# A change to a kernel

A Trainium2 kernel in Tile. Each change is traced through the code before it is run; then its result is given, and at the end why.

## The inputs

From the reference program:

~~~python
D_MODEL = 1024
BATCH = 1
SEQ = 256
DEPTH = 2
N_MIXERS = 2
N_RET_LAYERS = (DEPTH + 1) // 2
N_MLA_LAYERS = DEPTH // 2
MIX_WIDTH = D_MODEL
MEM_LEN = 256
MEM_HEADS = 4
MEM_HEAD_DIM = 64
MEM_WIDTH = MEM_HEADS * MEM_HEAD_DIM
TOK_WIDTH = MIX_WIDTH - MEM_WIDTH
RET_HEADS = 6
RET_DK = 128
RET_DV = TOK_WIDTH // RET_HEADS
RET_CHUNK = 128
RET_IN = 4 * TOK_WIDTH + MEM_WIDTH
MLA_HEADS = 6
MLA_NOPE = 64
MLA_ROPE = 32
MLA_DV = TOK_WIDTH // MLA_HEADS
MLA_Q_RANK = 256
MLA_KV_RANK = 128
MLA_IN = MLA_Q_RANK + MLA_KV_RANK + MLA_ROPE + MEM_WIDTH
MLA_SCALE = (MLA_NOPE + MLA_ROPE) ** -0.5
Q_BLOCK = 128
D_FF = 2816
FFN_RES_WEIGHT = 0.5
ROPE_THETA = 10000.0
NORM_EPS = 1e-6
kernel_name = "hybrid_retention_mla_memory_macaron_encoder"
_drawn_inputs = setup_inputs
def setup_inputs(seed: int = 0) -> dict:
    key = jax.random.key(seed)
    ks = jax.random.split(key, 17)
    f32 = jnp.float32
    def w(k, shape, fan_in):
        return jax.random.normal(k, shape, f32) * (fan_in ** -0.5)
    def gain(k, shape):
        return 1.0 + 0.02 * jax.random.normal(k, shape, f32)
    x = jax.random.normal(ks[0], (BATCH, SEQ, D_MODEL), f32)
    mem = jax.random.normal(ks[1], (BATCH, MEM_LEN, D_MODEL), f32)
    offsets = jax.random.randint(ks[2], (BATCH, 1), 0, 1024, dtype=jnp.int32)
    positions = (offsets + jnp.arange(SEQ, dtype=jnp.int32)[None, :]).astype(jnp.int32)
    base_decay = jnp.log(1.0 - 2.0 ** (-5.0 - jnp.arange(RET_HEADS, dtype=f32)))
    ret_log_decay = base_decay[None, None, :] * (1.0 + 0.05 * jax.random.normal(ks[10], (N_RET_LAYERS, 2, RET_HEADS), f32))
    return {
        "x": x,
        "mem": mem,
        "positions": positions,
        "norm_gains": gain(ks[3], (DEPTH, 6, D_MODEL)),
        "ffn_w_gu": w(ks[4], (DEPTH, 2, D_MODEL, 2 * D_FF), D_MODEL),
        "ffn_w_down": w(ks[5], (DEPTH, 2, D_FF, D_MODEL), D_FF),
        "w_o": w(ks[6], (DEPTH, MIX_WIDTH, D_MODEL), MIX_WIDTH),
        "mem_norm": gain(ks[7], (D_MODEL,)),
        "mem_w_kv": w(ks[8], (DEPTH, D_MODEL, 2 * MEM_WIDTH), D_MODEL),
        "ret_w_in": w(ks[9], (N_RET_LAYERS, D_MODEL, RET_IN), D_MODEL),
        "ret_log_decay": ret_log_decay,
        "ret_head_norm": gain(ks[11], (N_RET_LAYERS, RET_HEADS, RET_DV)),
        "mla_w_in": w(ks[12], (N_MLA_LAYERS, D_MODEL, MLA_IN), D_MODEL),
        "mla_q_norm": gain(ks[13], (N_MLA_LAYERS, MLA_Q_RANK)),
        "mla_kv_norm": gain(ks[14], (N_MLA_LAYERS, MLA_KV_RANK)),
        "mla_w_uq": w(ks[15], (N_MLA_LAYERS, MLA_Q_RANK, MLA_HEADS * (MLA_NOPE + MLA_ROPE)), MLA_Q_RANK),
        "mla_w_ukv": w(ks[16], (N_MLA_LAYERS, MLA_KV_RANK, MLA_HEADS * (MLA_NOPE + MLA_DV)), MLA_KV_RANK),
    }
def setup_inputs(seed=0):
    import zlib
    import numpy as np
    out = dict(_drawn_inputs(seed))
    spreads = {}
    factors = {'mem_norm': 7.669, 'ret_head_norm': 9.759, 'mla_q_norm': 5.77, 'mla_kv_norm': 3.926}
    for name, (base, spread) in spreads.items():
        noise = np.random.default_rng([zlib.crc32(name.encode()), seed]).standard_normal(out[name].shape)
        drawn = base * np.exp(spread * noise) if base else spread * noise
        out[name] = __import__('jax').numpy.asarray(drawn.astype(out[name].dtype))
    for name, factor in factors.items():
        out[name] = (out[name] * factor).astype(out[name].dtype)
    return out
~~~

## The kernel

This version passes the check below. Parts that the changes do not touch are left out, as marked.

~~~python
import math
from contextlib import ExitStack
import concourse.bass as bass
import concourse.tile as tile
from concourse import mybir
from concourse.masks import make_identity
from concourse._compat import with_exitstack
F32 = mybir.dt.float32
BF16 = mybir.dt.bfloat16
F32R = mybir.dt.float32r
I32 = mybir.dt.int32
AF = mybir.ActivationFunctionType
ALU = mybir.AluOpType
AX = mybir.AxisListType
P = 128
DM = 1024
KB = DM // P
FF = 2816
FC = 256
NFC = FF // FC
EPS = 1e-6
RH = 6
MH = 4
TWO_PI = 2.0 * math.pi
@with_exitstack
def kernel_body(ctx, tc, x, mem, positions, norm_gains, ffn_w_gu, ffn_w_down, w_o,
# ... lines 27 to 29 left out
    V, S, G, T = nc.vector, nc.scalar, nc.gpsimd, nc.tensor
    const = ctx.enter_context(tc.tile_pool(name="const", bufs=1))
    wp = ctx.enter_context(tc.tile_pool(name="wp", bufs=9))
    zp = ctx.enter_context(tc.tile_pool(name="zp", bufs=4))
    wk = ctx.enter_context(tc.tile_pool(name="wk", bufs=2))
    sm = ctx.enter_context(tc.tile_pool(name="sm", bufs=3))
    ps = ctx.enter_context(tc.tile_pool(name="ps", bufs=8, space=bass.MemoryType.PSUM))
    ctx.enter_context(tc.manual_schedule(engines={mybir.EngineType.PE}))
    def t2(name, n=512, dt=F32):
        return wk.tile([P, n], dt, name=name, tag="t2", bufs=7)
    def k1(name, n=256, dt=F32):
        return wk.tile([P, n], dt, name=name, tag="k1", bufs=13)
    def esm(name):
        return wk.tile([P, 512], F32, name=name, tag="e", bufs=5)
    def bank():
        return ps.tile([P, 512], F32, name="bank", tag="bank")
    def raw_tile():
        return wp.tile([P, 1024], F32, name="raw", tag="raw", bufs=5)
    def bcast(dst, src):
        nc.sync.dma_start(out=dst, in_=src.partition_broadcast(P))
    def gain_tile(src, tag):
        g = wk.tile([P, DM], F32, name=tag, tag=tag, bufs=1)
        bcast(g, src)
        return g
    def split(src, hi, lo):
        S.copy(out=hi, in_=src)
        V.tensor_tensor(out=lo, in0=src, in1=hi.bitcast(F32), op=ALU.subtract)
    def weights(src, cols):
        raw = raw_tile()
        dst = raw[:, :cols]
        if len(src.shape) == 3:
            dst = dst.rearrange("p (k n) -> p k n", k=src.shape[1])
        if len(src.shape) == 4:
            dst = dst.rearrange("p (k h n) -> p k h n", k=src.shape[1], h=src.shape[2])
            for k in range(src.shape[1]):
                nc.sync.dma_start(out=dst[:, k], in_=src[:, k])
        else:
            nc.sync.dma_start(out=dst, in_=src)
        wh = wp.tile([P, 1024], F32R, name="wh", tag="wh")
        wl = wp.tile([P, 1024], F32R, name="wl", tag="wl")
        split(raw[:, :cols], wh[:, :cols], wl[:, :cols])
        return wh, wl
    def mm3(dst, ah, al, bh, bl, start, stop):
        T.matmul(out=dst, lhsT=ah, rhs=bh, start=start, stop=False)
        T.matmul(out=dst, lhsT=ah, rhs=bl, start=False, stop=False)
        T.matmul(out=dst, lhsT=al, rhs=bh, start=False, stop=stop)
    def rsqrt(dst, src):
        G.tensor_tensor(out=dst, in0=src, in1=nhalf.broadcast_to(list(src.shape)), op=ALU.pow)
    def rstd_of(halves, scale, eps, tag):
        ss = sm.tile([P, 2], F32, name="ss", tag="ss")
        for i, h in enumerate(halves):
            junk = wk.tile([P, 512], BF16, name="junk", tag="junk", bufs=1)
            S.activation(out=junk[:, :h.shape[1]], in_=h, func=AF.Square, scale=scale,
                         accum_out=ss[:, i:i + 1])
        ms = sm.tile([P, 1], F32, name="ms", tag="ms")
        if len(halves) == 2:
            V.scalar_tensor_tensor(out=ms, in0=ss[:, 0:1], scalar=eps, in1=ss[:, 1:2],
                                   op0=ALU.add, op1=ALU.add)
        else:
            V.tensor_scalar(out=ms, in0=ss[:, 0:1], scalar1=eps, scalar2=None, op0=ALU.add)
        r = sm.tile([P, 1], F32, name=tag, tag=tag)
        rsqrt(r, ms)
        return r
    def transposes(srcs):
        tp = bank()
        for j, s in enumerate(srcs):
            T.transpose(out=tp[:s.shape[1], j * P:(j + 1) * P], in_=s, identity=ident)
        return tp
    def transposed(srcs, dsth, dstl):
        v = transposes(srcs)[:, :len(srcs) * P]
        split(v, dsth, dstl)
    def ztile():
        zh = zp.tile([P, KB * P], F32R, name="zh", tag="zh")
        zl = zp.tile([P, KB * P], F32R, name="zl", tag="zl")
        return zh, zl
    class Z:
        pass
    def halves(a):
        return [a[:, 0:512], a[:, 512:1024]]
    def pre(t, gain):
        z = Z()
        parts = []
        for i in range(2):
            p = t2("z")
            V.tensor_tensor(out=p, in0=halves(xt[t])[i], in1=halves(gain)[i], op=ALU.mult)
            parts.append(p)
        def put():
            z.h, z.l = ztile()
            for i in range(2):
                transposed([parts[i][:, j * P:(j + 1) * P] for j in range(4)], halves(z.h)[i], halves(z.l)[i])
            z.r = rstd_of(halves(xt[t]), 1.0 / 32.0, EPS, "rstd")
        z.put = put
        return z
    def post(t, accs, gain, half, next_gain):
        ys = []
        for i in range(2):
            y = t2("y")
            V.tensor_tensor(out=y, in0=accs[i], in1=halves(gain)[i], op=ALU.mult)
            ys.append(y)
        r = rstd_of(accs, 1.0 / 16.0 if half else 1.0 / 32.0, (4.0 if half else 1.0) * EPS, "prs")
        for i in range(2):
            xx = halves(xt[t])[i]
            V.scalar_tensor_tensor(out=xx, in0=ys[i], scalar=r, in1=xx, op0=ALU.mult, op1=ALU.add)
            if next_gain is None:
                nc.sync.dma_start(out=out[0, t * P:(t + 1) * P, i * 512:(i + 1) * 512], in_=xx)
        return None if next_gain is None else pre(t, next_gain)
    def ffn(l, j, zs, gains, extra=(), first=False):
        wgu, wd = ffn_w_gu[l, j], ffn_w_down[l, j]
        gu_w, d_w, act, at = {}, {}, {}, {}
        accs = [[None, None], [None, None]]
        extra = dict(extra)
        def load_gu(c):
            gu_w[c] = [weights(wgu[2 * u * P:(2 * u + 2) * P, :]
                               .rearrange("(k p) (h f) -> p k h f", p=P, h=2)[:, :, :, c * FC:(c + 1) * FC],
                               1024) for u in range(KB // 2)]
        def load_d(c):
            d_w[c] = [weights(wd[c * FC + b * P:c * FC + (b + 1) * P, :], 1024) for b in range(2)]
        def gu(t, c, part=None):
            z = zs[t]
            if c not in gu_w:
                load_gu(c)
            if part != 1:
                act[t, c] = bank()
            p = act[t, c]
            for k in range(KB) if part is None else range(part * 4, part * 4 + 4):
                wh, wl = gu_w[c][k // 2]
                n = slice((k % 2) * 512, (k % 2 + 1) * 512)
                m = slice(k * P, (k + 1) * P)
                mm3(p, z.h[:, m], z.l[:, m], wh[:, n], wl[:, n], k == 0, k == KB - 1)
            if part == 0:
                return
            s = k1("s")
            S.activation(out=s, in_=p[:, 0:FC], func=AF.Silu, scale=z.r)
            a = k1("a")
            V.scalar_tensor_tensor(out=a, in0=p[:, FC:2 * FC], scalar=z.r, in1=s,
                                   op0=ALU.mult, op1=ALU.mult)
            act[t, c] = a
        def tr(t, c):
            a = act.pop((t, c))
            ah, al = k1("ah", FC, F32R), k1("al", FC, F32R)
            transposed([a[:, 0:P], a[:, P:2 * P]], ah, al)
            at[t, c] = ah, al
        def down(t, c, hs=(0, 1)):
            if c not in d_w:
                load_d(c)
            ah, al = at[t, c]
            for i in hs:
                if c == 0:
                    accs[t][i] = bank()
                for b in range(2):
                    wh, wl = d_w[c][b]
                    n = slice(i * 512, (i + 1) * 512)
                    m = slice(b * P, (b + 1) * P)
                    mm3(accs[t][i], ah[:, m], al[:, m], wh[:, n], wl[:, n],
                        c == 0 and b == 0, c == NFC - 1 and b == 1)
        C = NFC - 1
        if first:
            gu(0, 0)
            zs[1].put()
            gu(1, 0, 0)
            tr(0, 0)
            gu(1, 0, 1)
            c0 = 1
            down(0, 0)
            tr(1, 0)
        else:
            gu(0, 0)
            gu(0, 1, 0)
# ... lines 198 to 233 left out
        gu(1, C, 1)
        z0 = post(0, accs[0], gain_post, True, next_gain)
        down(1, C - 1, (0,))
        tr(1, C)
        down(1, C - 1, (1,))
        down(1, C, (0,))
        if z0:
            z0.put()
        down(1, C, (1,))
        z1 = post(1, accs[1], gain_post, True, next_gain)
        return [z0, z1]
    class OutProj:
        def __init__(self, l, cs, order):
            self.l, self.cs, self.order, self.w = l, cs, order, {}
            self.accs = [None, None]
            self.done = [0, 0]
        def __call__(self, t, n=1, last=False, mid=None):
            blks = self.order[self.done[t]:self.done[t] + n]
            for k in blks:
# ... lines 253 to 267 left out
    class Mem:
        def __init__(self, l):
            self.l = l
        def load(self, mt):
            if mt == 0:
                self.gain = raw_tile()
# ... lines 274 to 284 left out
            self.parts = parts
        def put(self, mt):
            for i in range(2):
                tp = transposes([self.parts[i][:, j * P:(j + 1) * P] for j in range(4)])
                sub = lambda a: a.rearrange("p (j m) -> p j m", j=4)[:, :, mt * P:(mt + 1) * P]
                split(tp.rearrange("p (j m) -> p j m", j=4), sub(self.T[i][0]), sub(self.T[i][1]))
        def keys(self):
            self.w = [weights(mem_w_kv[self.l, 2 * u * P:(2 * u + 2) * P, :]
                              .rearrange("(k p) n -> p k n", p=P), 1024) for u in range(4)]
            self.mkT = wk.tile([P, 2, 256], F32, name="mkT", tag="mkT", bufs=1)
            p = bank()
            for b in range(2):
                for k in range(KB):
                    wh, wl = self.w[k // 2]
                    n = slice((k % 2) * 512 + b * P, (k % 2) * 512 + (b + 1) * P)
                    m = slice((k % 4) * 256, (k % 4 + 1) * 256)
                    th, tl = self.T[k // 4]
                    mm3(p[:, b * 256:(b + 1) * 256], wh[:, n], wl[:, n], th[:, m], tl[:, m],
                        k == 0, k == KB - 1)
            S.copy(out=self.mkT.rearrange("p b m -> p (b m)"), in_=p)
        def values(self):
            self.mv = wk.tile([P, 2, 256], F32, name="mv", tag="mvv", bufs=1)
            p = bank()
            for mt in range(2):
                for k in range(KB):
                    wh, wl = self.w[k // 2]
                    n = slice((k % 2) * 512 + 256, (k % 2) * 512 + 512)
                    m = slice((k % 4) * 256 + mt * P, (k % 4) * 256 + (mt + 1) * P)
                    th, tl = self.T[k // 4]
                    mm3(p[:, mt * 256:(mt + 1) * 256], th[:, m], tl[:, m], wh[:, n], wl[:, n],
                        k == 0, k == KB - 1)
            S.copy(out=self.mv.rearrange("p b m -> p (b m)"), in_=p)
    def put_T(o, cs, blk):
        for t in range(2):
            m = slice(blk * P, (blk + 1) * P)
            split(o[:, t * P:(t + 1) * P], cs[t][0][:, m], cs[t][1][:, m])
    class Head:
        def __init__(self, scale, q, k, v, rows, done):
            self.scale, self.q, self.k, self.v, self.rows, self.done = scale, q, k, v, rows, done
        def scores(self):
            sc = bank()
            for t in range(2):
                T.matmul(out=sc[:, t * 256:(t + 1) * 256], lhsT=self.q(t), rhs=self.k(), start=True, stop=True)
            v = sc.rearrange("p (n m) -> p n m", n=2)
            nb = sm.tile([P, 2], F32, name="nb", tag="nb")
            V.tensor_reduce(out=nb, in_=v, axis=AX.X, op=ALU.max)
            V.tensor_scalar(out=nb, in0=nb, scalar1=-self.scale, scalar2=None, op0=ALU.mult)
            e = self.e = esm("e")
            su = sm.tile([P, 2], F32, name="su", tag="su")
            for i in range(2):
                S.activation(out=e[:, i * 256:(i + 1) * 256], in_=v[:, i, :], func=AF.Exp, scale=self.scale,
                             bias=nb[:, i:i + 1], accum_out=su[:, i:i + 1])
            rs = sm.tile([P, 2], F32, name="rs", tag="rs")
            V.reciprocal(out=rs, in_=su)
            for i in range(2):
                V.tensor_scalar(out=e[:, i * 256:(i + 1) * 256], in0=e[:, i * 256:(i + 1) * 256],
                                scalar1=rs[:, i:i + 1], scalar2=None, op0=ALU.mult)
        def trans(self):
            tp = transposes([self.e[:, (t * 2 + m) * P:(t * 2 + m + 1) * P] for m in range(2) for t in range(2)])
            self.pT = esm("pT")
            S.copy(out=self.pT, in_=tp)
        def values(self):
            o, rows = self.done[0](), self.rows
            for m in range(2):
                T.matmul(out=o[rows, 0:256], lhsT=self.v(m), rhs=self.pT[:, m * 256:(m + 1) * 256],
                         start=m == 0, stop=m == 1)
            self.done[1](o)
    def mem_heads(mem_kv, qmT, cs):
        res = []
        for pr in range(2):
            hold = []
            def get(hold=hold):
                if not hold:
                    hold.append(bank())
                return hold[0]
            for hh in range(2):
                rows = slice(hh * 64, (hh + 1) * 64)
                res.append(Head(
                    64 ** -0.5,
                    lambda t, rows=rows, pr=pr: qmT[rows, pr, t * P:(t + 1) * P],
                    lambda rows=rows, pr=pr: mem_kv.mkT[rows, pr, :],
                    lambda m, c=(2 * pr + hh) * 64: mem_kv.mv[:, m, c:c + 64],
                    rows,
                    (get, (lambda o, pr=pr: put_T(o, cs, 6 + pr)) if hh else (lambda o: None))))
        return res
    def qm_tile():
        return wk.tile([P, 2, 256], F32, name="qmT", tag="qmT", bufs=1)
    def qm_put(qm, t, qmT):
        tp = transposes([qm[:, 0:P], qm[:, P:2 * P]])
        S.copy(out=qmT[:, :, t * P:(t + 1) * P], in_=tp[:, 0:256].rearrange("p (b q) -> p b q", b=2))
    def project(z, units, width, c0=0):
        p = bank()
        for k in range(KB):
            wh, wl, off = units[k]
            m = slice(k * P, (k + 1) * P)
            n = slice(off + c0, off + c0 + width)
            mm3(p[:, :width], z.h[:, m], z.l[:, m], wh[:, n], wl[:, n], k == 0, k == KB - 1)
        return p
    NI = 64 + 16
    def rope_angles():
        posi = sm.tile([P, 2], I32, name="posi", tag="posi", bufs=1)
        nc.sync.dma_start(out=posi, in_=positions.rearrange("o (t p) -> p (o t)", p=P))
        posf = sm.tile([P, 2], F32, name="posf", tag="posf", bufs=1)
        V.tensor_copy(out=posf, in_=posi)
# ... lines 389 to 412 left out
    def rope_tables(rr):
        v = rr.rearrange("p (w t n) -> p w t n", w=2, t=2)
        for t in range(2):
            for tabs, n0, n in ((rtab, 0, 64), (mtab, 64, 16)):
                tab = const.tile([P, 2, 2 * n], F32, name=f"tab{n}_{t}")
                S.activation(out=tab[:, :, n:2 * n], in_=v[:, :, t, n0:n0 + n], func=AF.Sin)
                V.tensor_copy(out=tab[:, 0, 0:n], in_=tab[:, 0, n:2 * n])
                V.tensor_scalar(out=tab[:, 1, 0:n], in0=tab[:, 1, n:2 * n], scalar1=-1.0, scalar2=None, op0=ALU.mult)
                tabs.append(tab)
    def rope(src, dst, heads, half, tab, tmp):
        c = tab[:, 0, :].unsqueeze(1).broadcast_to([P, heads, 2 * half])
        s0 = tab[:, 1, 0:half].unsqueeze(1).broadcast_to([P, heads, half])
        s1 = tab[:, 1, half:2 * half].unsqueeze(1).broadcast_to([P, heads, half])
        V.tensor_tensor(out=tmp[:, :, 0:half], in0=src[:, :, half:2 * half], in1=s0, op=ALU.mult)
        V.tensor_tensor(out=tmp[:, :, half:2 * half], in0=src[:, :, 0:half], in1=s1, op=ALU.mult)
        V.tensor_tensor(out=dst, in0=src, in1=c, op=ALU.mult)
        V.tensor_tensor(out=dst, in0=dst, in1=tmp, op=ALU.add)
    def heads_view(a, h):
        return a.rearrange("p (h d) -> p h d", h=h)
    def retention(zs, mkv, gains):
        w = ret_w_in[0]
        units = {}
        def load(key):
            if key in units:
                return units[key]
            kind, g = key
            res = []
            for u in range(4):
                rows = w[2 * u * P:(2 * u + 2) * P, :]
                if kind == "qm":
                    wh, wl = weights(rows[:, 3072:3328].rearrange("(k p) n -> p k n", p=P), 512)
                    width = 256
                else:
                    base = 0 if kind == "qk" else 1536
                    wh, wl = weights(rows[:, base:base + 1536].rearrange("(k p) (h f) -> p k h f", p=P, h=2)
                                     [:, :, :, g * 256:(g + 1) * 256], 1024)
                    width = 512
                res += [(wh, wl, 0), (wh, wl, width)]
            units[key] = res
            return res
        vs, gs, qkT, qr_, pTs, ypair, yns = {}, {}, {}, {}, {}, {}, {}
        cs = [None, None]
        def qk(g, t):
            p = project(zs[t], load(("qk", g)), 512)
            q = t2("qk")
            S.activation(out=q, in_=p, func=AF.Copy, scale=zs[t].r)
            qr, tmp = t2("qr"), t2("tmp")
            rope(heads_view(q, 4), heads_view(qr, 4), 4, 64, rtab[t], heads_view(tmp, 4))
            qr_[g, t] = qr
        def qk_put(g, t):
            if t == 0:
                qkT[g] = wk.tile([P, 4, 256], F32, name="qkT", tag="A", bufs=2)
            tp = transposes([qr_[g, t][:, j * P:(j + 1) * P] for j in range(4)])
            S.copy(out=qkT[g][:, :, t * P:(t + 1) * P], in_=heads_view(tp, 4))
        def vg(g, t):
# ... lines 468 to 472 left out
            rh = sm.tile([P, 1], F32, name="rh", tag="rh")
# ... lines 474 to 482 left out
        def distances():
            di = t2("di", 3 * P, I32)
            G.iota(out=di, pattern=[[1, 3 * P]], base=-P, channel_multiplier=-1)
            d = raw_tile()
            V.tensor_copy(out=d[:, 0:3 * P], in_=di)
            V.tensor_scalar(out=d[:, 384:512], in0=d[:, P:2 * P], scalar1=0.0, scalar2=None, op0=ALU.max)
            V.tensor_scalar(out=d[:, 512:640], in0=d[:, P:2 * P], scalar1=-1.0, scalar2=0.0, op0=ALU.mult, op1=ALU.max)
            dist.append(d)
        def decay(h):
            d = dist[0]
            dec = wk.tile([P, 3 * P], F32, name="dec", tag="dec", bufs=2)
            arg = dec[:, P:2 * P]
            V.tensor_scalar(out=arg, in0=d[:, 512:640], scalar1=lgb[:, RH + h:RH + h + 1], scalar2=None, op0=ALU.mult)
            V.scalar_tensor_tensor(out=arg, in0=d[:, 384:512], scalar=lgb[:, h:h + 1], in1=arg,
                                   op0=ALU.mult, op1=ALU.add)
            S.activation(out=dec[:, 0:P], in_=d[:, 0:P], func=AF.Exp, scale=nlgb[:, h:h + 1])
            S.activation(out=dec[:, 2 * P:3 * P], in_=d[:, 2 * P:3 * P], func=AF.Exp, scale=lgb[:, h:h + 1])
            S.activation(out=arg, in_=arg, func=AF.Exp)
            return dec
        def scores(g):
            for hh in range(2):
                dec = decay(2 * g + hh)
                sc = bank()
                for s in range(2):
                    T.matmul(out=sc[:, s * 256:(s + 1) * 256], lhsT=qkT[g][:, 2 + hh, s * P:(s + 1) * P],
                             rhs=qkT[g][:, hh, :], start=True, stop=True)
                pT = esm("pTr")
                for s in range(2):
                    V.scalar_tensor_tensor(out=pT[:, s * 256:(s + 1) * 256], in0=sc[:, s * 256:(s + 1) * 256],
                                           scalar=P ** -0.5, in1=dec[:, P - s * P:3 * P - s * P],
                                           op0=ALU.mult, op1=ALU.mult)
                pTs[g, hh] = pT
        def values(g):
            yp = bank()
            for hh in range(2):
                for t in range(2):
                    for s in range(2):
                        T.matmul(out=yp[:, t * 256 + hh * P:t * 256 + (hh + 1) * P],
                                 lhsT=pTs[g, hh][:, s * 256 + t * P:s * 256 + (t + 1) * P],
                                 rhs=vs[g, s][:, hh * P:(hh + 1) * P], start=s == 0, stop=s == 1)
            for t in range(2):
                mv_ = sm.tile([P, 2, 2], F32, name="mv", tag="mv")
                for hh in range(2):
                    st = sm.tile([P, 6], F32, name="st", tag="st")
                    V.bn_stats(out=st, in_=yp[:, t * 256 + hh * P:t * 256 + (hh + 1) * P])
                    V.bn_aggr(out=mv_[:, hh, :], in_=st)
                ve = sm.tile([P, 2], F32, name="ve", tag="ve")
                V.tensor_scalar(out=ve, in0=mv_[:, :, 1], scalar1=EPS, scalar2=None, op0=ALU.add)
                rs = sm.tile([P, 2], F32, name="lrs", tag="lrs")
                rsqrt(rs, ve)
                nm = sm.tile([P, 2], F32, name="nm", tag="nm")
                V.scalar_tensor_tensor(out=nm, in0=mv_[:, :, 0], scalar=-1.0, in1=rs, op0=ALU.mult, op1=ALU.mult)
                yn = k1("yn")
                for hh in range(2):
                    S.activation(out=yn[:, hh * P:(hh + 1) * P],
                                 in_=yp[:, t * 256 + hh * P:t * 256 + (hh + 1) * P],
                                 func=AF.Identity, scale=rs[:, hh:hh + 1], bias=nm[:, hh:hh + 1])
                V.tensor_tensor(out=yn, in0=yn, in1=gs[g, t], op=ALU.mult)
                yns[g, t] = yn
        def y_put(g, t):
            sl = slice(g * 256, (g + 1) * 256)
            yn = yns[g, t]
            transposed([yn[:, 0:P], yn[:, P:2 * P]], cs[t][0][:, sl], cs[t][1][:, sl])
        qms = {}
        def qm(t):
            p = project(zs[t], load(("qm", 0)), 256)
            qms[t] = k1("qm")
            S.activation(out=qms[t], in_=p[:, 0:256], func=AF.Copy, scale=zs[t].r)
# ... lines 551 to 561 left out
        M = mem_heads(mkv, qmT, cs)
# ... lines 563 to 599 left out
        W = OutProj(0, cs, [0, 1, 6, 7, 2, 3, 4, 5])
# ... lines 601 to 613 left out
        z0 = post(0, W.accs[0], gain_post, False, next_gain)
# ... lines 615 to 619 left out
    def mla(zs, mkv, gains):
        NQ = 416
        SC = 96 ** -0.5
        gc = wk.tile([P, 384], F32, name="gc", tag="dec", bufs=2)
        bcast(gc[:, 0:256], mla_q_norm[0])
        bcast(gc[:, 256:384], mla_kv_norm[0])
        qT = wk.tile([P, RH, 256], F32, name="mqT", tag="A", bufs=2)
        kT = wk.tile([P, RH, 256], F32, name="mkTT", tag="A", bufs=2)
        units, uq, ukv = [], [], []
        lats, qms, cTs, krs = {}, {}, {}, {}
        vv, qs_, ks_ = {}, {}, {}
        cs = [None, None]
        def lat(t):
            if not units:
                for k in range(KB):
                    wh, wl = weights(mla_w_in[0, k * P:(k + 1) * P, :], 672)
                    units.append((wh, wl, 0))
            p = project(zs[t], units, NQ)
            la = lats[t] = t2("lat", NQ)
            S.activation(out=la, in_=p[:, :NQ], func=AF.Copy, scale=zs[t].r)
            cn = t2("cn", 384)
            for a, b, sc, tag in ((0, 256, 1.0 / 16.0, "rq"), (256, 384, 128 ** -0.5, "rkv")):
                r = rstd_of([la[:, a:b]], sc, EPS, tag)
                V.scalar_tensor_tensor(out=cn[:, a:b], in0=la[:, a:b], scalar=r, in1=gc[:, a:b],
                                       op0=ALU.mult, op1=ALU.mult)
            kr = krs[t] = wk.tile([P, 32], F32, name="kr", tag="kr", bufs=2)
            krt = wk.tile([P, 96], F32, name="krt", tag="krt", bufs=2)
            rope(heads_view(la[:, 384:416], 1), heads_view(kr, 1), 1, 16, mtab[t], heads_view(krt[:, 0:32], 1))
            lats[t] = cn
        def lat_put(t):
            cTs[t] = [k1("cT", 256, F32R) for _ in range(4)]
            cn = lats[t]
            transposed([cn[:, j * P:(j + 1) * P] for j in range(2)], cTs[t][0], cTs[t][1])
            transposed([cn[:, 256:384]], cTs[t][2][:, 0:P], cTs[t][3][:, 0:P])
        def qm(t):
            p = project(zs[t], units, 256, NQ)
            qms[t] = k1("qm")
            S.activation(out=qms[t], in_=p[:, 0:256], func=AF.Copy, scale=zs[t].r)
        def up_q(t, i):
            if not uq:
                uq.extend(weights(mla_w_uq[0, k * P:(k + 1) * P, :], 576) for k in range(2))
            p = bank()
            for k in range(2):
                wh, wl = uq[k]
                m = slice(k * P, (k + 1) * P)
                n = slice(i * 288, (i + 1) * 288)
                mm3(p[:, :288], cTs[t][0][:, m], cTs[t][1][:, m], wh[:, n], wl[:, n], k == 0, k == 1)
            qs = qs_[t, i] = wk.tile([P, 3, 96], F32, name="qs", tag="s2", bufs=2)
            S.copy(out=qs, in_=heads_view(p[:, :288], 3))
            tmp = wk.tile([P, 96], F32, name="krt", tag="krt", bufs=2)
            rope(qs[:, :, 64:96], qs[:, :, 64:96], 3, 16, mtab[t], heads_view(tmp, 3))
        def q_put(t, i):
            tp = transposes([qs_[t, i][:, j, :] for j in range(3)])
            S.copy(out=qT[0:96, 3 * i:3 * i + 3, t * P:(t + 1) * P], in_=heads_view(tp[0:96, 0:384], 3))
        def up_kv(t, i):
            if not ukv:
                ukv.extend(weights(mla_w_ukv[0, :, j * 576:(j + 1) * 576], 576) for j in range(2))
            p = bank()
            n0 = i * 384
            for a, b in ((n0, min(n0 + 384, 576)), (max(n0, 576), n0 + 384)):
                if a < b:
                    wh, wl = ukv[a // 576]
                    c = a % 576
                    mm3(p[:, a - n0:b - n0], cTs[t][2][:, 0:P], cTs[t][3][:, 0:P], wh[:, c:c + b - a],
                        wl[:, c:c + b - a], True, True)
            pv = heads_view(p[:, 0:384], 2)
            ks = ks_[t, i] = wk.tile([P, 2, 96], F32, name="ks", tag="s2", bufs=2)
            S.copy(out=ks[:, :, 0:64], in_=pv[:, :, 0:64])
            V.tensor_copy(out=ks[:, :, 64:96], in_=krs[t].unsqueeze(1).broadcast_to([P, 2, 32]))
            vv[t, i] = k1("v")
            S.copy(out=heads_view(vv[t, i], 2), in_=pv[:, :, 64:192])
        def k_put(t, i):
            tp = transposes([ks_[t, i][:, j, :] for j in range(2)])
            S.copy(out=kT[0:96, 2 * i:2 * i + 2, t * P:(t + 1) * P], in_=heads_view(tp[0:96, 0:256], 2))
        mkv.keys()
        mkv.values()
        lat(0)
        qm(0)
        zs[1].put()
        qmT = qm_tile()
        qm_put(qms[0], 0, qmT)
        lat(1)
        lat_put(0)
        qm(1)
        up_q(0, 0)
        up_q(0, 1)
        qm_put(qms[1], 1, qmT)
        cs[:] = [ztile(), ztile()]
        M = mem_heads(mkv, qmT, cs)
        up_kv(0, 0)
        q_put(0, 0)
        lat_put(1)
        M[0].scores()
        up_kv(0, 1)
        q_put(0, 1)
        k_put(0, 0)
        up_q(1, 0)
        up_kv(0, 2)
        k_put(0, 1)
        M[1].scores()
        up_q(1, 1)
        q_put(1, 0)
        k_put(0, 2)
        M[0].trans()
        up_kv(1, 0)
        q_put(1, 1)
        M[2].scores()
        up_kv(1, 1)
        gain_post, next_gain = gains()
        k_put(1, 0)
        M[1].trans()
        M[0].values()
        up_kv(1, 2)
        k_put(1, 1)
        M[3].scores()
        M[1].values()
        M[2].trans()
        k_put(1, 2)
        def head(h):
            return Head(SC, lambda t: qT[0:96, h, t * P:(t + 1) * P], lambda: kT[0:96, h, :],
                        lambda m: vv[m, h // 2][:, (h % 2) * P:(h % 2 + 1) * P], slice(0, P),
                        (bank, lambda o: put_T(o, cs, h)))
        H = M + [head(h) for h in range(RH)]
        W = OutProj(1, cs, [6, 7, 0, 1, 2, 3, 4, 5])
        for i in range(4, 10):
            H[i].scores()
            if i >= 6:
                W(0, 1)
            H[i - 1].trans()
            H[i - 2].values()
        W(0, 1)
        W(1, 2)
        H[9].trans()
        H[8].values()
        W(0, 1)
        W(1, 1)
        H[9].values()
        W(1, 1)
        W(0, 2, True)
        z0 = post(0, W.accs[0], gain_post, False, next_gain)
        W(1, 2)
        W(1, 2, True, z0.put)
        z1 = post(1, W.accs[1], gain_post, False, next_gain)
        return [z0, z1]
    ident = const.tile([P, P], F32, name="ident")
    nhalf = const.tile([P, 1], F32, name="nhalf")
    xt = [const.tile([P, DM], F32, name=f"x{t}") for t in range(2)]
    for t in range(2):
        for i in range(2):
            nc.sync.dma_start(out=halves(xt[t])[i], in_=x[0, t * P:(t + 1) * P, i * 512:(i + 1) * 512])
        if t == 0:
            g0 = gain_tile(norm_gains[0, 0], "gpre")
    make_identity(nc, ident)
    V.memset(nhalf, -0.5)
    S.activation(out=sm.tile([P, 1], F32, name="warm", tag="ms"), in_=nhalf, func=AF.Silu)
    def gpre(l, j):
        return gain_tile(norm_gains[l, j], "gpre")
    def gpost(l, j):
        return gain_tile(norm_gains[l, j], "gpost")
    zs = [pre(0, g0), pre(1, g0)]
    lgb = const.tile([P, 2 * RH], F32, name="lgb")
    nlgb = const.tile([P, RH], F32, name="nlgb")
    mtab, rtab = [], []
    angles = []
    def tables():
        angles.append(rope_angles())
    def tables2():
        rope_tables(angles.pop())
        bcast(lgb, ret_log_decay[0].rearrange("a h -> (a h)"))
        V.tensor_scalar(out=nlgb, in0=lgb[:, RH:2 * RH], scalar1=-1.0, scalar2=None, op0=ALU.mult)
    def mem_extra(m):
        def first():
            m.load(0)
        def second():
            m.put(0)
            m.load(1)
        def third():
            m.put(1)
        return {6: first, 7: second, 8: third}
    zs[0].put()
    m0 = Mem(0)
    zs = ffn(0, 0, zs, lambda: (gpost(0, 1), gpre(0, 2)), {3: tables, 4: tables2, **mem_extra(m0)}, first=True)
    zs = retention(zs, m0, lambda: (gpost(0, 3), gpre(0, 4)))
    zs = ffn(0, 1, zs, lambda: (gpost(0, 5), gpre(1, 0)))
    m1 = Mem(1)
    zs = ffn(1, 0, zs, lambda: (gpost(1, 1), gpre(1, 2)), mem_extra(m1))
    zs = mla(zs, m1, lambda: (gpost(1, 3), gpre(1, 4)))
    ffn(1, 1, zs, lambda: (gpost(1, 5), None))
_INS = ['x', 'mem', 'positions', 'norm_gains', 'ffn_w_gu', 'ffn_w_down', 'w_o', 'mem_norm', 'mem_w_kv',
        'ret_w_in', 'ret_log_decay', 'ret_head_norm', 'mla_w_in', 'mla_q_norm', 'mla_kv_norm',
        'mla_w_uq', 'mla_w_ukv']
_OUTS = [((1, 256, 1024), 'float32')]
def kernel(**inputs):
# ... lines 813 to 819 left out
    ins = {name: _np.ascontiguousarray(inputs[name]) for name in _INS}
    def inv(dim):
        e = _np.arange(0, dim, 2, dtype=_np.float32) / _np.float32(dim)
        return _np.float32(1.0) / _np.power(_np.float32(10000.0), e)
    ins["inv_freq"] = _np.concatenate([inv(128), inv(32)]).astype(_np.float32)
    for name, a in ins.items():
        arrays[f"in_{name}_dram"] = a
        args.append(nc.dram_tensor(f"in_{name}_dram", a.shape, _mybir.dt.from_np(a.dtype), kind="ExternalInput").ap())
    for i, (shape, dtype) in enumerate(_OUTS):
        dt = _mybir.dt.from_np(_np.dtype(dtype))
        args.append(nc.dram_tensor(f"out_{i}_dram", shape, dt, kind="ExternalOutput").ap())
# ... lines 831 to 836 left out
~~~

## The check

Each version is built for the chip and then run in the instruction-level simulator with its race detector on. The run must end, and the outputs must be finite and agree with the reference within bounds. A version can fail by a data race, a semaphore race, a deadlock, NaN or inf, wrong values, a read of memory that it has not written, or a refusal by the build. The simulator fills memory that was never written with NaN and refuses most reads of bytes that still belong to an earlier tile. Tile gives a tile its slot at its first write; tiles of one tag take their slots in the order in which the code first writes them, while other ready work may be reordered; a deadlock over slots is found when the kernel is built. The race detector takes semaphore waits and drains, with what follows from them, as order. Queue order serves between TensorE's matmuls and transposes, except in the row-tile case below; on another engine it does not order a compute instruction's write after an earlier compute instruction's read, whatever the distance. It also counts as data races, when nothing orders them, two engines on one PSUM bank and 32-partition quadrant, reads included; two matmuls from different row tiles of one tiling mode into one bank and quadrant; and two Pool instructions in which different Q7 cores both read or both write the same 16 partitions, the cores being counted from each operand's start partition. A wait on an engine's compute instruction covers its earlier compute instructions. Most reads of SBUF or PSUM bytes last written under another tensor's name are refused, padding included.

## Change 1, to the kernel above

~~~diff
--- before.py
+++ after.py
@@ -1,5 +1,5 @@
 import math
-from contextlib import ExitStack
+from contextlib import ExitStack, nullcontext
 import concourse.bass as bass
 import concourse.tile as tile
 from concourse import mybir
@@ -54,7 +54,7 @@
     def split(src, hi, lo):
         S.copy(out=hi, in_=src)
         V.tensor_tensor(out=lo, in0=src, in1=hi.bitcast(F32), op=ALU.subtract)
-    def weights(src, cols):
+    def load_raw(src, cols):
         raw = raw_tile()
         dst = raw[:, :cols]
         if len(src.shape) == 3:
@@ -65,10 +65,25 @@
                 nc.sync.dma_start(out=dst[:, k], in_=src[:, k])
         else:
             nc.sync.dma_start(out=dst, in_=src)
+        return raw
+    def split_raw(raw, cols, pieces=1):
         wh = wp.tile([P, 1024], F32R, name="wh", tag="wh")
         wl = wp.tile([P, 1024], F32R, name="wl", tag="wl")
-        split(raw[:, :cols], wh[:, :cols], wl[:, :cols])
+        n = cols // pieces
+        for i in range(pieces):
+            sl = slice(i * n, (i + 1) * n)
+            split(raw[:, sl], wh[:, sl], wl[:, sl])
         return wh, wl
+    def weights(src, cols):
+        return split_raw(load_raw(src, cols), cols)
+    def k_blocks(w, c0, width):
+        per = 1024 // width
+        res = []
+        for u in range(KB // per):
+            wh, wl = weights(w[u * per * P:(u + 1) * per * P, c0:c0 + width]
+                             .rearrange("(k p) n -> p k n", p=P), per * width)
+            res += [(wh, wl, k * width) for k in range(per)]
+        return res
     def mm3(dst, ah, al, bh, bl, start, stop):
         T.matmul(out=dst, lhsT=ah, rhs=bh, start=start, stop=False)
         T.matmul(out=dst, lhsT=ah, rhs=bl, start=False, stop=False)
@@ -113,11 +128,12 @@
             p = t2("z")
             V.tensor_tensor(out=p, in0=halves(xt[t])[i], in1=halves(gain)[i], op=ALU.mult)
             parts.append(p)
-        def put():
+        def put(after=None):
             z.h, z.l = ztile()
             for i in range(2):
                 transposed([parts[i][:, j * P:(j + 1) * P] for j in range(4)], halves(z.h)[i], halves(z.l)[i])
-            z.r = rstd_of(halves(xt[t]), 1.0 / 32.0, EPS, "rstd")
+            with tc.issue_after(after) if after else nullcontext():
+                z.r = rstd_of(halves(xt[t]), 1.0 / 32.0, EPS, "rstd")
         z.put = put
         return z
     def post(t, accs, gain, half, next_gain):
@@ -133,15 +149,17 @@
             if next_gain is None:
                 nc.sync.dma_start(out=out[0, t * P:(t + 1) * P, i * 512:(i + 1) * 512], in_=xx)
         return None if next_gain is None else pre(t, next_gain)
-    def ffn(l, j, zs, gains, extra=(), first=False):
+    def gu_src(wgu, c, u):
+        return (wgu[2 * u * P:(2 * u + 2) * P, :]
+                .rearrange("(k p) (h f) -> p k h f", p=P, h=2)[:, :, :, c * FC:(c + 1) * FC])
+    def ffn(l, j, zs, gains, extra=(), first=None):
         wgu, wd = ffn_w_gu[l, j], ffn_w_down[l, j]
         gu_w, d_w, act, at = {}, {}, {}, {}
         accs = [[None, None], [None, None]]
+        silu = [None]
         extra = dict(extra)
         def load_gu(c):
-            gu_w[c] = [weights(wgu[2 * u * P:(2 * u + 2) * P, :]
-                               .rearrange("(k p) (h f) -> p k h f", p=P, h=2)[:, :, :, c * FC:(c + 1) * FC],
-                               1024) for u in range(KB // 2)]
+            gu_w[c] = [weights(gu_src(wgu, c, u), 1024) for u in range(KB // 2)]
         def load_d(c):
             d_w[c] = [weights(wd[c * FC + b * P:c * FC + (b + 1) * P, :], 1024) for b in range(2)]
         def gu(t, c, part=None):
@@ -159,7 +177,7 @@
             if part == 0:
                 return
             s = k1("s")
-            S.activation(out=s, in_=p[:, 0:FC], func=AF.Silu, scale=z.r)
+            silu[0] = S.activation(out=s, in_=p[:, 0:FC], func=AF.Silu, scale=z.r).ins
             a = k1("a")
             V.scalar_tensor_tensor(out=a, in0=p[:, FC:2 * FC], scalar=z.r, in1=s,
                                    op0=ALU.mult, op1=ALU.mult)
@@ -184,6 +202,7 @@
                         c == 0 and b == 0, c == NFC - 1 and b == 1)
         C = NFC - 1
         if first:
+            gu_w[0] = [split_raw(r, 1024, 2 if i == 0 else 1) for i, r in enumerate(first)]
             gu(0, 0)
             zs[1].put()
             gu(1, 0, 0)
@@ -238,7 +257,7 @@
         down(1, C - 1, (1,))
         down(1, C, (0,))
         if z0:
-            z0.put()
+            z0.put(silu[0])
         down(1, C, (1,))
         z1 = post(1, accs[1], gain_post, True, next_gain)
         return [z0, z1]
@@ -289,31 +308,33 @@
                 sub = lambda a: a.rearrange("p (j m) -> p j m", j=4)[:, :, mt * P:(mt + 1) * P]
                 split(tp.rearrange("p (j m) -> p j m", j=4), sub(self.T[i][0]), sub(self.T[i][1]))
         def keys(self):
-            self.w = [weights(mem_w_kv[self.l, 2 * u * P:(2 * u + 2) * P, :]
-                              .rearrange("(k p) n -> p k n", p=P), 1024) for u in range(4)]
+            w = k_blocks(mem_w_kv[self.l], 0, 256)
             self.mkT = wk.tile([P, 2, 256], F32, name="mkT", tag="mkT", bufs=1)
             p = bank()
             for b in range(2):
                 for k in range(KB):
-                    wh, wl = self.w[k // 2]
-                    n = slice((k % 2) * 512 + b * P, (k % 2) * 512 + (b + 1) * P)
+                    wh, wl, off = w[k]
+                    n = slice(off + b * P, off + (b + 1) * P)
                     m = slice((k % 4) * 256, (k % 4 + 1) * 256)
                     th, tl = self.T[k // 4]
                     mm3(p[:, b * 256:(b + 1) * 256], wh[:, n], wl[:, n], th[:, m], tl[:, m],
                         k == 0, k == KB - 1)
             S.copy(out=self.mkT.rearrange("p b m -> p (b m)"), in_=p)
-        def values(self):
-            self.mv = wk.tile([P, 2, 256], F32, name="mv", tag="mvv", bufs=1)
+        def values(self, mts=(0, 1)):
+            if 0 in mts:
+                self.w = k_blocks(mem_w_kv[self.l], 256, 256)
+                self.mv = wk.tile([P, 2, 256], F32, name="mv", tag="mvv", bufs=1)
             p = bank()
-            for mt in range(2):
+            for mt in mts:
                 for k in range(KB):
-                    wh, wl = self.w[k // 2]
-                    n = slice((k % 2) * 512 + 256, (k % 2) * 512 + 512)
+                    wh, wl, off = self.w[k]
+                    n = slice(off, off + 256)
                     m = slice((k % 4) * 256 + mt * P, (k % 4) * 256 + (mt + 1) * P)
                     th, tl = self.T[k // 4]
                     mm3(p[:, mt * 256:(mt + 1) * 256], th[:, m], tl[:, m], wh[:, n], wl[:, n],
                         k == 0, k == KB - 1)
-            S.copy(out=self.mv.rearrange("p b m -> p (b m)"), in_=p)
+            a, b = mts[0], mts[-1] + 1
+            S.copy(out=self.mv[:, a:b, :], in_=heads_view(p[:, a * 256:b * 256], b - a))
     def put_T(o, cs, blk):
         for t in range(2):
             m = slice(blk * P, (blk + 1) * P)
@@ -372,12 +393,12 @@
     def qm_put(qm, t, qmT):
         tp = transposes([qm[:, 0:P], qm[:, P:2 * P]])
         S.copy(out=qmT[:, :, t * P:(t + 1) * P], in_=tp[:, 0:256].rearrange("p (b q) -> p b q", b=2))
-    def project(z, units, width, c0=0):
+    def project(z, units, width):
         p = bank()
         for k in range(KB):
             wh, wl, off = units[k]
             m = slice(k * P, (k + 1) * P)
-            n = slice(off + c0, off + c0 + width)
+            n = slice(off, off + width)
             mm3(p[:, :width], z.h[:, m], z.l[:, m], wh[:, n], wl[:, n], k == 0, k == KB - 1)
         return p
     NI = 64 + 16
@@ -437,17 +458,15 @@
                 return units[key]
             kind, g = key
             res = []
-            for u in range(4):
-                rows = w[2 * u * P:(2 * u + 2) * P, :]
-                if kind == "qm":
-                    wh, wl = weights(rows[:, 3072:3328].rearrange("(k p) n -> p k n", p=P), 512)
-                    width = 256
-                else:
-                    base = 0 if kind == "qk" else 1536
-                    wh, wl = weights(rows[:, base:base + 1536].rearrange("(k p) (h f) -> p k h f", p=P, h=2)
+            if kind == "qm":
+                res = k_blocks(w, 3072, 256)
+            else:
+                base = 0 if kind == "qk" else 1536
+                for u in range(4):
+                    rows = w[2 * u * P:(2 * u + 2) * P, base:base + 1536]
+                    wh, wl = weights(rows.rearrange("(k p) (h f) -> p k h f", p=P, h=2)
                                      [:, :, :, g * 256:(g + 1) * 256], 1024)
-                    width = 512
-                res += [(wh, wl, 0), (wh, wl, width)]
+                    res += [(wh, wl, 0), (wh, wl, 512)]
             units[key] = res
             return res
         vs, gs, qkT, qr_, pTs, ypair, yns = {}, {}, {}, {}, {}, {}, {}
@@ -625,16 +644,14 @@
         bcast(gc[:, 256:384], mla_kv_norm[0])
         qT = wk.tile([P, RH, 256], F32, name="mqT", tag="A", bufs=2)
         kT = wk.tile([P, RH, 256], F32, name="mkTT", tag="A", bufs=2)
-        units, uq, ukv = [], [], []
+        units, uq, ukv = {}, [], []
         lats, qms, cTs, krs = {}, {}, {}, {}
         vv, qs_, ks_ = {}, {}, {}
         cs = [None, None]
         def lat(t):
-            if not units:
-                for k in range(KB):
-                    wh, wl = weights(mla_w_in[0, k * P:(k + 1) * P, :], 672)
-                    units.append((wh, wl, 0))
-            p = project(zs[t], units, NQ)
+            if "lat" not in units:
+                units["lat"] = k_blocks(mla_w_in[0], 0, NQ)
+            p = project(zs[t], units["lat"], NQ)
             la = lats[t] = t2("lat", NQ)
             S.activation(out=la, in_=p[:, :NQ], func=AF.Copy, scale=zs[t].r)
             cn = t2("cn", 384)
@@ -652,7 +669,9 @@
             transposed([cn[:, j * P:(j + 1) * P] for j in range(2)], cTs[t][0], cTs[t][1])
             transposed([cn[:, 256:384]], cTs[t][2][:, 0:P], cTs[t][3][:, 0:P])
         def qm(t):
-            p = project(zs[t], units, 256, NQ)
+            if "qm" not in units:
+                units["qm"] = k_blocks(mla_w_in[0], NQ, 256)
+            p = project(zs[t], units["qm"], 256)
             qms[t] = k1("qm")
             S.activation(out=qms[t], in_=p[:, 0:256], func=AF.Copy, scale=zs[t].r)
         def up_q(t, i):
@@ -664,7 +683,9 @@
                 m = slice(k * P, (k + 1) * P)
                 n = slice(i * 288, (i + 1) * 288)
                 mm3(p[:, :288], cTs[t][0][:, m], cTs[t][1][:, m], wh[:, n], wl[:, n], k == 0, k == 1)
-            qs = qs_[t, i] = wk.tile([P, 3, 96], F32, name="qs", tag="s2", bufs=2)
+            if i == 0:
+                qs_[t] = t2("qs", 576)
+            qs = qs_[t, i] = heads_view(qs_[t][:, i * 288:(i + 1) * 288], 3)
             S.copy(out=qs, in_=heads_view(p[:, :288], 3))
             tmp = wk.tile([P, 96], F32, name="krt", tag="krt", bufs=2)
             rope(qs[:, :, 64:96], qs[:, :, 64:96], 3, 16, mtab[t], heads_view(tmp, 3))
@@ -683,7 +704,9 @@
                     mm3(p[:, a - n0:b - n0], cTs[t][2][:, 0:P], cTs[t][3][:, 0:P], wh[:, c:c + b - a],
                         wl[:, c:c + b - a], True, True)
             pv = heads_view(p[:, 0:384], 2)
-            ks = ks_[t, i] = wk.tile([P, 2, 96], F32, name="ks", tag="s2", bufs=2)
+            if i == 0:
+                ks_[t] = t2("ks", 576)
+            ks = ks_[t, i] = heads_view(ks_[t][:, i * 192:(i + 1) * 192], 2)
             S.copy(out=ks[:, :, 0:64], in_=pv[:, :, 0:64])
             V.tensor_copy(out=ks[:, :, 64:96], in_=krs[t].unsqueeze(1).broadcast_to([P, 2, 32]))
             vv[t, i] = k1("v")
@@ -692,48 +715,47 @@
             tp = transposes([ks_[t, i][:, j, :] for j in range(2)])
             S.copy(out=kT[0:96, 2 * i:2 * i + 2, t * P:(t + 1) * P], in_=heads_view(tp[0:96, 0:256], 2))
         mkv.keys()
-        mkv.values()
         lat(0)
         qm(0)
         zs[1].put()
+        mkv.values((0,))
+        lat(1)
+        lat_put(0)
         qmT = qm_tile()
         qm_put(qms[0], 0, qmT)
-        lat(1)
-        lat_put(0)
         qm(1)
         up_q(0, 0)
         up_q(0, 1)
+        lat_put(1)
         qm_put(qms[1], 1, qmT)
+        up_kv(0, 0)
+        up_kv(0, 1)
         cs[:] = [ztile(), ztile()]
         M = mem_heads(mkv, qmT, cs)
-        up_kv(0, 0)
+        M[0].scores()
+        up_kv(0, 2)
+        up_q(1, 0)
+        up_q(1, 1)
+        M[1].scores()
         q_put(0, 0)
-        lat_put(1)
-        M[0].scores()
-        up_kv(0, 1)
         q_put(0, 1)
         k_put(0, 0)
-        up_q(1, 0)
-        up_kv(0, 2)
-        k_put(0, 1)
-        M[1].scores()
-        up_q(1, 1)
-        q_put(1, 0)
-        k_put(0, 2)
-        M[0].trans()
         up_kv(1, 0)
-        q_put(1, 1)
-        M[2].scores()
         up_kv(1, 1)
         gain_post, next_gain = gains()
+        M[0].trans()
+        k_put(0, 1)
+        up_kv(1, 2)
+        mkv.values((1,))
+        k_put(0, 2)
+        M[1].trans()
+        M[2].scores()
+        q_put(1, 0)
+        q_put(1, 1)
         k_put(1, 0)
-        M[1].trans()
+        k_put(1, 1)
         M[0].values()
-        up_kv(1, 2)
-        k_put(1, 1)
         M[3].scores()
-        M[1].values()
-        M[2].trans()
         k_put(1, 2)
         def head(h):
             return Head(SC, lambda t: qT[0:96, h, t * P:(t + 1) * P], lambda: kT[0:96, h, :],
@@ -741,34 +763,56 @@
                         (bank, lambda o: put_T(o, cs, h)))
         H = M + [head(h) for h in range(RH)]
         W = OutProj(1, cs, [6, 7, 0, 1, 2, 3, 4, 5])
-        for i in range(4, 10):
-            H[i].scores()
-            if i >= 6:
-                W(0, 1)
-            H[i - 1].trans()
-            H[i - 2].values()
-        W(0, 1)
-        W(1, 2)
+        H[2].trans()
+        H[1].values()
+        H[4].scores()
+        H[3].trans()
+        H[5].scores()
+        H[2].values()
+        H[6].scores()
+        H[4].trans()
+        H[3].values()
+        W(0)
+        H[7].scores()
+        H[5].trans()
+        H[4].values()
+        W(1)
+        H[8].scores()
+        H[6].trans()
+        H[5].values()
+        W(0)
+        H[9].scores()
+        H[7].trans()
+        H[6].values()
+        W(0)
+        H[8].trans()
+        H[7].values()
+        W(1)
+        W(0)
         H[9].trans()
         H[8].values()
-        W(0, 1)
-        W(1, 1)
+        W(0, 2)
         H[9].values()
-        W(1, 1)
+        W(1)
         W(0, 2, True)
         z0 = post(0, W.accs[0], gain_post, False, next_gain)
-        W(1, 2)
+        W(1, 3)
         W(1, 2, True, z0.put)
         z1 = post(1, W.accs[1], gain_post, False, next_gain)
         return [z0, z1]
     ident = const.tile([P, P], F32, name="ident")
     nhalf = const.tile([P, 1], F32, name="nhalf")
     xt = [const.tile([P, DM], F32, name=f"x{t}") for t in range(2)]
-    for t in range(2):
-        for i in range(2):
-            nc.sync.dma_start(out=halves(xt[t])[i], in_=x[0, t * P:(t + 1) * P, i * 512:(i + 1) * 512])
-        if t == 0:
-            g0 = gain_tile(norm_gains[0, 0], "gpre")
+    def load_x(t, i):
+        nc.sync.dma_start(out=halves(xt[t])[i], in_=x[0, t * P:(t + 1) * P, i * 512:(i + 1) * 512])
+    g0 = wk.tile([P, DM], F32, name="gpre", tag="gpre", bufs=1)
+    for i in range(2):
+        load_x(0, i)
+        bcast(halves(g0)[i], norm_gains[0, 0, i * 512:(i + 1) * 512])
+    first = [load_raw(gu_src(ffn_w_gu[0, 0], 0, u), 1024) for u in range(2)]
+    for i in range(2):
+        load_x(1, i)
+    first += [load_raw(gu_src(ffn_w_gu[0, 0], 0, u), 1024) for u in range(2, 4)]
     make_identity(nc, ident)
     V.memset(nhalf, -0.5)
     S.activation(out=sm.tile([P, 1], F32, name="warm", tag="ms"), in_=nhalf, func=AF.Silu)
@@ -776,7 +820,9 @@
         return gain_tile(norm_gains[l, j], "gpre")
     def gpost(l, j):
         return gain_tile(norm_gains[l, j], "gpost")
-    zs = [pre(0, g0), pre(1, g0)]
+    zs = [pre(0, g0)]
+    zs[0].put()
+    zs.append(pre(1, g0))
     lgb = const.tile([P, 2 * RH], F32, name="lgb")
     nlgb = const.tile([P, RH], F32, name="nlgb")
     mtab, rtab = [], []
@@ -796,9 +842,8 @@
         def third():
             m.put(1)
         return {6: first, 7: second, 8: third}
-    zs[0].put()
     m0 = Mem(0)
-    zs = ffn(0, 0, zs, lambda: (gpost(0, 1), gpre(0, 2)), {3: tables, 4: tables2, **mem_extra(m0)}, first=True)
+    zs = ffn(0, 0, zs, lambda: (gpost(0, 1), gpre(0, 2)), {3: tables, 4: tables2, **mem_extra(m0)}, first=first)
     zs = retention(zs, m0, lambda: (gpost(0, 3), gpre(0, 4)))
     zs = ffn(0, 1, zs, lambda: (gpost(0, 5), gpre(1, 0)))
     m1 = Mem(1)
~~~

### Trace

1. Hunks in order.
 - Import of `nullcontext`.
 - `weights` becomes `load_raw` + `split_raw`, with `k_blocks` added (tags raw, wh, wl).
 - `put(after=None)` wraps `rstd_of` in `tc.issue_after`.
 - `gu_src` is factored out; `first` becomes a list of raw tiles; `silu[0]` keeps an instruction.
 - `Mem.keys` and `Mem.values` load separate weights; `values` takes `mts`.
 - `project` loses `c0`; retention's "qm" and mla's "lat"/"qm" use `k_blocks`.
 - qs and ks move from tag s2 (bufs 2) to t2 (bufs 7) with 576 columns.
 - The mla order and the OutProj interleave change (tags e, k1, zh, bank).
 - The start loads x and the gain in halves and gu weights early; `zs[0].put()` comes before `pre(1, g0)`.

2. `k_blocks` indices. Width 256: `per = 4`, two units, 4 × 256 = 1024 columns, offsets 0, 256, 512, 768. Width 416: `per = 2`, four units, 832 columns, offsets 0 and 416. Block k = 5 at width 256 is unit 1, offset 256, from rows 4P + P = 5P. The last, k = 7, is offset 768, rows 7P. The source has three dims, so `load_raw` takes `"p (k n) -> p k n"`; the split covers the same columns. Keys read 0:256 and values 256:512 of `mem_w_kv`, matching the old `b * P` and `+ 256` offsets. In mla, lat reads 0:416 and qm 416:672, as the old `c0 = NQ` did. Indices agree.

3. Half-calls of `values`. `values((0,))` writes `p[:, 0:256]` and copies `self.mv[:, 0:1, :]`; `values((1,))` takes a new bank, writes `p[:, 256:512]`, and copies `p[:, 256:512]` into `mv[:, 1:2, :]`. `heads_view(..., 1)` gives [P,1,256]; it is defined before the call runs. Does a head read `mv` block 1 too early? `mkv.values((1,))` stands before `M[0].values()`, the first reader. Default `mts=(0, 1)` gives a = 0, b = 2, the whole bank. Each start flag clears the bank's written bits, and the skill's PSUM page warns that this can break another open group; here the groups run one after the other, and clearing bits leaves the finished group's data.

4. wh/wl, 9 slots, in mla. First-write order: keys 2, lat 4, qm 2, values 2, uq 2, ukv 2, then OutProj. At `mkv.values((0,))`, keys are finished: live lat 4 + qm 2 + values 2 = 8. `lat(1)` then ends lat's 4, `qm(1)` ends qm's 2. At ukv: values 2 + uq 2 + ukv 2 = 6. So PE never needs a tile whose slot is held by a later PE instruction, as far as these loads go. OutProj's loading is partly left out; by its counters W(0) runs 1, 1, 1, 1, 2, 2 = 8 blocks and W(1) 1, 1, 1, 3, 2 = 8. The widest lead is 8 against 3, five blocks held, if each holds one pair.

5. Zh/zl, 4 slots. What `self.T` is lies in left-out lines; its columns run to 1024 and it is an h/l pair, so take the heavier case of two ztiles. `zs[1].put()` now comes while T is still needed: z0, T0, T1, z1 = 4, the FFN's own pairs having had their last `gu` read. `cs` is first written by `put_T` after `M[1].values()`; by then qm(0), qm(1) and `values((1,))` have run, freeing all four. `z0.put` at the end finds zs pairs free too. No cycle.

6. Tag e, 5 slots, through the new head order. e0, e1, pT0 gives 3, then 2; pT1 gives 3, then 2; e2 gives 3; `M[0].values` leaves pT1, e2; e3 gives 3; pT2 gives 4, then 3; `H[1].values` leaves 2; e4 gives 3; pT3 gives 4, then 3; e5 gives 4; `H[2].values` leaves 3; e6 gives 4; pT4 is the fifth: pT3, e4, e5, e6, pT4, then e4 goes. `H[3].values` leaves 3. The pattern repeats with peak 5 to pT7. It fits at every step.

7. Tag k1, 13 slots. qm0, then cT×4 = 5; qm0 freed; qm1 = 5; `up_q(0,*)` releases two, 3; `lat_put(1)` 7; qm1 freed, 6; v00, v01, v02 bring 9, then cT pair released, 7; `up_q(1,*)` 5; three v's 8. Under 13.

8. Tag t2, 7 slots. zs[1]'s two parts, la0, cn0 = 4; after put, cn0, la1, cn1; then cn1 + qs0; then qs0, ks0, qs1, ks1 = 4 at most. Post's y and z tiles follow after the q_put and k_put calls. qs views use 288·i, ending at 576; ks views 192·i, ending at 576. Each view is written whole (0:64 by S, 64:96 by V for ks; all 96 by S for qs) before its transpose. Dict keys `t` and `(t, i)` do not collide. Space: 7 slots grow by 256 B, 1792 B; s2 gave back 2 × 1152 = 2304 B, if no left-out line uses s2. The full total cannot be formed.

9. Are all operands ready in the new order? `k_put` covers (0,0), (0,1), (0,2), (1,0), (1,1), (1,2) and `q_put` all four, each after its `up_*`, all before `H[4].scores()`. First W(0) takes block 6 after `H[3].values()`, and `put_T` for blocks 6 and 7 ran at H[1] and H[3]. Third W(0) takes block 0, from H[4], done. The fourth takes block 1 = H[5], done; `W(0, 2)` blocks 2, 3 = H[6], H[7], done; the last `W(0, 2, True)` blocks 4, 5, after `H[9].values()`. W(1) at that time is behind. All are written first.

10. Banks. The memory pair holds one bank from `M[0].values()` to `M[1].values()`, writing rows 0:64 and 64:128: column tiles in different quadrants, which the skill's PSUM page allows in one bank. Four accumulators plus one scores, one transpose and one values bank is 7 of 8. The row-tiled scores of heads 0 and 1 go to separate banks.

11. `z0.put(silu[0])`. Does the edge make a cycle? The last Silu is from `gu(1, C, 1)`, issued before `post(0, ...)`; the Square of `z0` comes later in code. The edge points backwards on ScalarE, and the Silu needs only earlier work. The junk tile (one slot), ss and ms keep code order, so post(1)'s Square follows it without being needed by it. The `.ins` attribute is an unseen builder detail.

12. Start. `first` fills four of five raw slots; `gu_w[0]` is set before `gu(0, 0)` tests `if c not in gu_w`. Pieces 2 splits 0:512 and 512:1024, all covered. Both gain halves are written before `pre(0, g0)`. `make_identity` and the `nhalf` memset precede `zs[0].put()`; `gpre` has one slot, reused only after `pre(1, g0)`.

13. Weighing: no fault stands in the printed lines. The riskiest new access is `M[0].values()` reading `mv` block 1 from the split `values`, closed by `mkv.values((1,))` ahead of it; next is tag e at exactly 5. What remains is unseen: `self.T`'s pool, OutProj's body, and the builder's handling of `.ins`. The forecast is a pass.

Verdict before the run: it passes the check (chance of passing: 82 in 100).

### Result

The version passed the check.

## Why change 1 passed

A near version deadlocked:

~~~text
DeadlockException: Deadlock detected!
Tile wh_6592 (needed by I-6594, InstTensorCopy from kernel.py::55) is waiting for a slot of tag 'wh' (without tag= or offset=, a tile's tag is its name) of pool 'wp' (bufs=9); all of that tag's slots are held by wh_6487, wh_6493, wh_6499, wh_6505, wh_6562, wh_6568, wh_6574, wh_6580, wh_6586.
Tile raw_6888 (needed by I-6889, InstDMACopy from kernel.py::67) is waiting for a slot of tag 'raw' (without tag= or offset=, a tile's tag is its name) of pool 'wp' (bufs=5); all of that tag's slots are held by raw_6590, raw_6596, raw_6602, raw_6832, raw_6838.
[cut]
~~~

From that version to this one (the hunks that bear on the fault; 2 others are left out):

~~~diff
--- before.py
+++ after.py
@@ -77,4 +77,12 @@
     def weights(src, cols):
         return split_raw(load_raw(src, cols), cols)
+    def k_blocks(w, c0, width):
+        per = 1024 // width
+        res = []
+        for u in range(KB // per):
+            wh, wl = weights(w[u * per * P:(u + 1) * per * P, c0:c0 + width]
+                             .rearrange("(k p) n -> p k n", p=P), per * width)
+            res += [(wh, wl, k * width) for k in range(per)]
+        return res
     def mm3(dst, ah, al, bh, bl, start, stop):
         T.matmul(out=dst, lhsT=ah, rhs=bh, start=start, stop=False)
@@ -301,12 +309,11 @@
                 split(tp.rearrange("p (j m) -> p j m", j=4), sub(self.T[i][0]), sub(self.T[i][1]))
         def keys(self):
-            self.w = [weights(mem_w_kv[self.l, 2 * u * P:(2 * u + 2) * P, :]
-                              .rearrange("(k p) n -> p k n", p=P), 1024) for u in range(4)]
+            w = k_blocks(mem_w_kv[self.l], 0, 256)
             self.mkT = wk.tile([P, 2, 256], F32, name="mkT", tag="mkT", bufs=1)
             p = bank()
             for b in range(2):
                 for k in range(KB):
-                    wh, wl = self.w[k // 2]
-                    n = slice((k % 2) * 512 + b * P, (k % 2) * 512 + (b + 1) * P)
+                    wh, wl, off = w[k]
+                    n = slice(off + b * P, off + (b + 1) * P)
                     m = slice((k % 4) * 256, (k % 4 + 1) * 256)
                     th, tl = self.T[k // 4]
@@ -316,10 +323,11 @@
         def values(self, mts=(0, 1)):
             if 0 in mts:
+                self.w = k_blocks(mem_w_kv[self.l], 256, 256)
                 self.mv = wk.tile([P, 2, 256], F32, name="mv", tag="mvv", bufs=1)
             p = bank()
             for mt in mts:
                 for k in range(KB):
-                    wh, wl = self.w[k // 2]
-                    n = slice((k % 2) * 512 + 256, (k % 2) * 512 + 512)
+                    wh, wl, off = self.w[k]
+                    n = slice(off, off + 256)
                     m = slice((k % 4) * 256 + mt * P, (k % 4) * 256 + (mt + 1) * P)
                     th, tl = self.T[k // 4]
@@ -639,14 +645,12 @@
         qT = wk.tile([P, RH, 256], F32, name="mqT", tag="A", bufs=2)
         kT = wk.tile([P, RH, 256], F32, name="mkTT", tag="A", bufs=2)
-        units, uq, ukv = [], [], []
+        units, uq, ukv = {}, [], []
         lats, qms, cTs, krs = {}, {}, {}, {}
         vv, qs_, ks_ = {}, {}, {}
         cs = [None, None]
         def lat(t):
-            if not units:
-                for k in range(KB):
-                    wh, wl = weights(mla_w_in[0, k * P:(k + 1) * P, :], 672)
-                    units.append((wh, wl, 0))
-            p = project(zs[t], units, NQ)
+            if "lat" not in units:
+                units["lat"] = k_blocks(mla_w_in[0], 0, NQ)
+            p = project(zs[t], units["lat"], NQ)
             la = lats[t] = t2("lat", NQ)
             S.activation(out=la, in_=p[:, :NQ], func=AF.Copy, scale=zs[t].r)
@@ -666,5 +670,7 @@
             transposed([cn[:, 256:384]], cTs[t][2][:, 0:P], cTs[t][3][:, 0:P])
         def qm(t):
-            p = project(zs[t], units, 256, NQ)
+            if "qm" not in units:
+                units["qm"] = k_blocks(mla_w_in[0], NQ, 256)
+            p = project(zs[t], units["qm"], 256)
             qms[t] = k1("qm")
             S.activation(out=qms[t], in_=p[:, 0:256], func=AF.Copy, scale=zs[t].r)
~~~

The risk is tag `wh` (`bufs=9`; `wl` likewise), because this change moves `mkv.values((0,))` behind `lat(0)`, `qm(0)` and `zs[1].put()`, and `mkv.values((1,))` later still.

In the near version `keys` kept four 1024-column tiles in `self.w` until `values((1,))`. `lat(0)` then wanted eight 672-column tiles, so 4 + 8 = 12 against 9. The message shows this: four held tiles, wh_6487 to wh_6505, likely the memory weights, and five, wh_6562 to wh_6586, likely lat's first five; wh_6592 would be the sixth. The PE order is manual, so `values((1,))` cannot run before `lat(0)` to free the four. The `raw` wait likely follows, its tiles waiting for splits.

`k_blocks` packs each use by itself: keys 2, lat 4, qm 2, values 2. Keys' two tiles have their last reader before lat's projection, so `values((0,))` finds 4 + 2 + 2 = 8 held. `lat(1)` and `qm(1)` then release six before `uq` and `ukv`, which bring the total to 6.

In the kernel before the change, `mkv.values()` directly after `mkv.keys()` released the four before lat's eight. The rule, that a tile waits for a slot that other tiles hold, comes from the message; that a holder's readers must finish first comes from the Tile page, where a tile's release depends on all its accessors.

The trace in hindsight. The forecast was right. Step 4 decided it: "live lat 4 + qm 2 + values 2 = 8", then 6 with `uq` and `ukv`; both recount correctly against 9 slots. Step 13 ranked the `mv` read as riskiest, while the near version broke at the `wh` slots that step 4 had already closed.

Step 4's OutProj loading, step 5's `self.T`, step 8's space total and step 11's `.ins` rested on left-out lines or unseen builder behaviour. The pass settles that the build accepts `.ins` with `issue_after`, that the space fits and that no slot cycle remains. It settles nothing about a chip.

To carry over. When a change delays the last reader of weight tiles past another load of the same tag under a manual PE order, add up the tiles still awaiting a reader at each new load and compare with `bufs`.
